# A change to a kernel

A Trainium2 kernel in raw Bass. Each change is traced through the code before it is run; then its result is given, and at the end why.

## The inputs

From the reference program:

~~~python
D_MODEL = 1024
BATCH = 1
SEQ = 512
DEPTH = 2
GRID_W = 64
CTX_LEN = 256
HEAD_DIM = 64
A_HEADS = D_MODEL // 128
A_KV_HEADS = A_HEADS // 4
A_GROUP = A_HEADS // A_KV_HEADS
B_HEADS = D_MODEL // 256
B_VDIM = 2 * HEAD_DIM
A_WIDTH = A_HEADS * HEAD_DIM
B_WIDTH = B_HEADS * B_VDIM
D_MIX = A_WIDTH + B_WIDTH
A_Q = A_HEADS * HEAD_DIM
A_KV = A_KV_HEADS * HEAD_DIM
B_QK = B_HEADS * 2 * HEAD_DIM
B_V = B_HEADS * B_VDIM
COL_SIZES = (A_Q, A_KV, A_KV, B_QK, B_QK, B_V)
D_IN = sum(COL_SIZES)
D_FF = ((8 * D_MODEL // 3 + 127) // 128) * 128
CONV_W = 3
Q_BLOCK = 128
ROPE_THETA = 10000.0
EPS = 1e-6
kernel_name = "hybrid_gqa_diffattn_convffn_dit"
_drawn_inputs = setup_inputs
def setup_inputs(seed: int = 0) -> dict:
    key = jax.random.key(seed)
    ks = jax.random.split(key, 24)
    f32 = jnp.float32
    nrm = lambda k, shape, s: jax.random.normal(k, shape, f32) * s
    return {
        "x": nrm(ks[0], (BATCH, SEQ, D_MODEL), 1.0),
        "c": nrm(ks[1], (BATCH, D_MODEL), 1.0),
        "ctx": nrm(ks[2], (BATCH, CTX_LEN, D_MODEL), 1.0),
        "c_ctx": nrm(ks[3], (D_MODEL,), 1.0),
        "w_ada": nrm(ks[4], (DEPTH, D_MODEL, 6 * D_MODEL), 0.3 * D_MODEL ** -0.5),
        "b_ada": nrm(ks[5], (DEPTH, 6 * D_MODEL), 0.02),
        "g_attn": 1.0 + nrm(ks[6], (DEPTH, D_MODEL), 0.02),
        "w_in": nrm(ks[7], (DEPTH, D_MODEL, D_IN), D_MODEL ** -0.5),
        "g_qa": 1.0 + nrm(ks[8], (DEPTH, HEAD_DIM), 0.02),
        "g_ka": 1.0 + nrm(ks[9], (DEPTH, HEAD_DIM), 0.02),
        "lam_q1": nrm(ks[10], (DEPTH, HEAD_DIM), 0.1),
        "lam_k1": nrm(ks[11], (DEPTH, HEAD_DIM), 0.1),
        "lam_q2": nrm(ks[12], (DEPTH, HEAD_DIM), 0.1),
        "lam_k2": nrm(ks[13], (DEPTH, HEAD_DIM), 0.1),
        "g_sub": 1.0 + nrm(ks[14], (DEPTH, B_VDIM), 0.02),
        "w_o": nrm(ks[15], (DEPTH, D_MIX, D_MODEL), D_MIX ** -0.5),
        "g_ffn": 1.0 + nrm(ks[16], (DEPTH, D_MODEL), 0.02),
        "w_up": nrm(ks[17], (DEPTH, D_MODEL, 2 * D_FF), D_MODEL ** -0.5),
        "conv_w": nrm(ks[18], (DEPTH, CONV_W, 2 * D_FF), CONV_W ** -0.5),
        "conv_b": nrm(ks[19], (DEPTH, 2 * D_FF), 0.02),
        "w_down": nrm(ks[20], (DEPTH, D_FF, D_MODEL), D_FF ** -0.5),
        "g_final": 1.0 + nrm(ks[21], (D_MODEL,), 0.02),
    }
def setup_inputs(seed=0):
    import zlib
    import numpy as np
    out = dict(_drawn_inputs(seed))
    spreads = {}
    factors = {'g_attn': 8.0,
     'g_qa': 8.0,
     'g_ka': 8.0,
     'lam_q1': 8.0,
     'lam_k1': 8.0,
     'lam_q2': 4.483,
     'lam_k2': 3.747,
     'g_sub': 8.0,
     'g_ffn': 8.0,
     'conv_b': 8.0,
     'g_final': 2.742}
    for name, (base, spread) in spreads.items():
        noise = np.random.default_rng([zlib.crc32(name.encode()), seed]).standard_normal(out[name].shape)
        drawn = base * np.exp(spread * noise) if base else spread * noise
        out[name] = __import__('jax').numpy.asarray(drawn.astype(out[name].dtype))
    for name, factor in factors.items():
        out[name] = (out[name] * factor).astype(out[name].dtype)
    return out
~~~

## The kernel

This version passes the check below. Parts that the changes do not touch are left out, as marked.

~~~python
import math
from contextlib import ExitStack
import concourse.bass as bass
from concourse import mybir
D = 1024
DEPTH = 2
SEQ, CTX = 512, 256
TOK = SEQ + CTX
GRID_W = 64
P = 128
HD = 64
KT = D // P
A_HEADS, A_KV, B_HEADS = D // 128, D // 512, D // 256
FF_TILES = ((8 * D // 3 + 127) // 128)
EPS = 1e-6
SCALE = HD ** -0.5
# ... lines 17 to 19 left out
UNIT_K = 2
IN_UNITS = KT // UNIT_K
PARTS = [8, 8, FF_TILES - 16]
LAYER_UNITS = 6 * IN_UNITS + KT + 2 * FF_TILES + len(PARTS) * KT
N_UNITS = DEPTH * LAYER_UNITS
RAW, RING = 2, 4
PROBS = 8
# ... lines 27 to 33 stand in the diff
LAM_INIT = [0.8 - 0.6 * math.exp(-0.3 * l) for l in range(DEPTH)]
S_IDENT, S_ONES = 0, 128
S_COS, S_SIN = 256, 512
S_BADA = 768
S_GATTN = S_BADA + DEPTH * N_ADA
S_GFFN = S_GATTN + DEPTH * KT
S_GFIN = S_GFFN + DEPTH * KT
# ... lines 41 to 50 left out
def in_unit(l, p, c):
    return unit0(l) + (2 * p + c) * IN_UNITS
def wo_unit(l):
    return unit0(l) + 6 * IN_UNITS
def up_unit(l, part):
    return wo_unit(l) + KT + sum(2 * n + KT for n in PARTS[:part])
# ... lines 57 to 60 left out
def unit_runs(a, b):
    cuts = [a] + [c for l in range(DEPTH) for c in (unit0(l), wo_unit(l)) if a < c < b] + [b]
# ... lines 63 to 66 left out
def chunk_plan():
    plan = []
    for l in range(DEPTH):
        last = l == DEPTH - 1
        for p in range(3):
            for c in range(2):
                ch = dict(l=l, p=p, c=c, q=len(plan), unit=in_unit(l, p, c), tiles=[])
# ... lines 74 to 90 left out
                    ch["tiles"].append(dict(t=t, maps=maps, v=v, cols=cols))
# ... lines 92 to 96 left out
        for x in ch["tiles"]:
# ... lines 98 to 117 left out
def attention_plan():
# ... lines 119 to 121 left out
    for l in range(DEPTH):
        for p in range(3):
            items = []
# ... lines 125 to 154 left out
            for i, it in enumerate(items):
                T = it["T"]
# ... lines 157 to 176 left out
def backbone(nc, x_in, cc_in, small_in, lam_in, ada_in, w_in, out, x_spill):
# ... lines 178 to 180 left out
    AX = mybir.AxisListType
    chunks = chunk_plan()
    phases = attention_plan()
    def chunk_of(l, p, c):
        return chunks[6 * l + 2 * p + c]
    def phase_of(l, p):
        return phases[3 * l + p]
    base = -(-nc.sbuf_base // 64) * 64
    KB = 1024
    R_X = base
    R_H = R_X + 35 * KB
    R_QKV = R_H + 48 * KB
    R_O = R_QKV + 48 * KB
    R_W = R_O + 24 * KB
    R_TAB = R_W + 40 * KB
    R_SMALL = R_TAB + 4 * KB
    at = [R_SMALL]
    def place(name, shape, dt, offset):
        return nc.alloc_sbuf_tensor_at(name, shape, dt, offset=offset)
# ... lines 200 to 206 left out
    x_sb = place("x_sb", [P, KT, TOK], f32, R_X)
    p_sb = place("p_sb", [P, PROBS, TOK], f32, R_X)
    ptmp = place("ptmp", [P, TOK], f32, R_X + 24 * KB)
    pt_at = [R_X + 27 * KB, R_X + 31 * KB, R_TAB]
    pt_hi = [place(f"pt_hi{i}", [P, SEQ], f32r, pt_at[i]) for i in range(TURNS)]
    pt_lo = [place(f"pt_lo{i}", [P, SEQ], f32r, pt_at[i] + 2 * KB) for i in range(TURNS)]
    raw = place("raw", [P, 6, CHUNK], f32, R_X)
    raw_10 = place("raw_10", [P, 6, CHUNK], f32, R_O + 12 * KB)
    raw_20 = place("raw_20", [P, 4, CHUNK], f32, R_O + 18 * KB)
    raw_20c = place("raw_20c", [P, 2, CHUNK], f32, R_TAB)
    rawsq = place("rawsq", [P, 6, CHUNK], f32, R_X + 9 * KB)
    split = place("split", [P, 2, 10, 2, HD], f32, R_X + 18 * KB)
    rope1 = place("rope1", [P, 6, HD], f32, R_X + 28 * KB)
    rope2 = place("rope2", [P, 6, HD], f32, R_X + 28 * KB + 1536)
    roped = place("roped", [P, 2, 6, HD], f32, R_X + 31 * KB)
    c_bc = place("c_bc", [P, 2, D], f32, R_X + 24 * KB)
    sqsum = place("sqsum", [P, TOK], f32, R_X + 32 * KB)
    h_hi = place("h_hi", [P, KT, TOK], f32r, R_H)
    h_lo = place("h_lo", [P, KT, TOK], f32r, R_H + 24 * KB)
    y_sb = place("y_sb", [P, KT, SEQ], f32, R_H)
    osq = place("osq", [P, 2, TOK], f32, R_H)
    dgo = place("dgo", [P, 4, P], f32, R_H + 6 * KB)
    qk = place("qk", [P, 12, TOK], f32r, R_QKV)
    v_hi = place("v_hi", [P, 6, 256], f32r, R_QKV + 36 * KB)
    v_lo = place("v_lo", [P, 6, 256], f32r, R_QKV + 42 * KB)
    oh = place("oh", [P, KT, TOK], f32r, R_QKV)
    ol = place("ol", [P, KT, TOK], f32r, R_QKV + 24 * KB)
    a_hi = place("a_hi", [P, 8, TOK], f32r, R_QKV)
    a_lo = place("a_lo", [P, 8, TOK], f32r, R_QKV + 24 * KB)
    o_sb = place("o_sb", [P, KT, TOK], f32, R_O)
    conv_g = place("conv_g", [P, TOK], f32, R_O)
    conv_v = place("conv_v", [P, TOK], f32, R_O + 3 * KB)
    sqt = place("sqt", [P, 2, TOK], f32, R_O)
    ht = place("ht", [P, 2, TOK], f32, R_O + 6 * KB)
# ... lines 241 to 246 stand in the diff
    w_hi = place("w_hi", [P, RING, UNIT], f32r, R_W + 8 * KB)
    w_lo = place("w_lo", [P, RING, UNIT], f32r, R_W + 24 * KB)
    tabs = place("tabs", [P, 4, 4, HD], f32, R_TAB)
    sm = small("sm", [P, S_END])
    mod = small("mod", [P, 2, DEPTH * N_ADA])
    ada_sum = small("ada_sum", [P, 2, 4])
# ... lines 253 to 260 left out
    head_ss = small("head_ss", [P, 36])
    head_sd = small("head_sd", [P, 36])
    head_r = small("head_r", [P, 36])
    nb = small("nb", [P, 8])
    rs = small("rs", [P, 8])
    ri = small("ri", [P, 8])
    rl = small("rl", [P, 8])
# ... lines 268 to 273 stand in the diff
        if (ch["p"], ch["c"]) == (2, 0):
            return raw_20[:, t, :] if t < 4 else raw_20c[:, t - 4, :]
        return raw[:, t, :]
    ident = sm[:, S_IDENT:S_IDENT + P]
    ones = sm[:, S_ONES:S_ONES + P]
    ctx = ExitStack()
    with ctx:
        ps = ctx.enter_context(nc.psum_tensor("ps", [P, 8, 512], f32))
# ... lines 282 to 285 left out
        c_loaded = sem("c_loaded")
        c_ready = sem("c_ready")
        ada_loaded = [sem("ada_loaded0"), sem("ada_loaded1")]
        first_ada_loaded = [sem(f"first_ada_loaded{i}") for i in range(FIRST_ADA // ADA_GROUP)]
        ada_used = sem("ada_used")
# ... lines 291 to 301 left out
        split_lo_done = sem("split_lo_done")
# ... lines 303 to 315 left out
        pv_done = sem("pv_done")
# ... lines 317 to 343 left out
        class Steps:
            def __init__(self, eng, s):
                self.eng, self.s, self.n, self.i, self.per, self.k = eng, s, 0, 0, 0, 0
            def mark(self, ins):
                self.k += 1
                ins.then_inc(self.s, 1)
# ... lines 350 to 362 left out
        def wait_unit(e, c, i=0):
            l, r = divmod(c, LAYER_UNITS)
            done_in = l * 6 + min(r, 6 * IN_UNITS) // IN_UNITS
            if r < 6 * IN_UNITS and r % IN_UNITS == IN_UNITS - 1:
                e.wait_ge(acc_done, chunks[l * 6 + r // IN_UNITS]["tiles"][-1]["acc"] + 1)
# ... lines 368 to 375 left out
        def norm_counts(j):
            tiles = sum(n_tiles(g) for g in norms[:j])
            hs = sum(len(g) * KT for g in norms[:j])
            return tiles, hs
# ... lines 380 to 392 left out
        @block.sync
        def _(sp):
            def load_unit(c, i=0, first=False):
                if not first:
                    sp.wait_ge(w_lo_done, 4 * i + (c - RAW + 1))
                n = unit_width(c)
                sp.dma_start(w_raw[:, c % RAW, 0:n], w_in[4 * i + c, :, 0:n]).then_inc(w_loaded[c % RAW], 16)
# ... lines 400 to 408 stand in the diff
                    with sp.Fori(0, (d - c) // RING) as i:
                        for j in range(RING):
                            load_unit(c + j, i)
            load_c()
            sp.dma_start(sm[:, :], small_in).then_inc(small_loaded, 16)
            sp.dma_start(lamv[:, :, :, :].rearrange("p l a k -> p (l a k)"), lam_in).then_inc(small_loaded, 16)
            for g in range(FIRST_ADA // ADA_GROUP):
                a = slice(g * ADA_GROUP, (g + 1) * ADA_GROUP)
                sp.dma_start(ada_first[:, a, :], ada_in[a, :, :].rearrange("a p k -> p a k")) \
                    .then_inc(first_ada_loaded[g], 16)
            sp.dma_start(x_sb[:, :, :], x_in).then_inc(x_loaded, 16)
            for n in range(RING):
                load_unit(n, first=n < RAW)
            a = FIRST_ADA
            for j in range(2):
                load_ada(a + j, first=True)
            for j in range(RING):
                load_unit(RING + j)
# ... lines 427 to 433 stand in the diff
                b = slice(g * ADA_GROUP, (g + 1) * ADA_GROUP)
# ... lines 435 to 452 stand in the diff
                with sp.Fori(0, n // 2) as i:
                    for j in (0, 2):
                        for unit in (u + j, u + j + 1):
                            load_unit(unit, i)
                        for tile in (a + j, a + j + 1):
                            load_ada(tile, i)
                a += 2 * n
                u = down_unit(0, part) + RING
                if part == 1:
                    units(u, u + KT)
                else:
                    for j in range(KT):
                        load_unit(u + j)
                        if part == 0 or j % 2 == 0:
                            load_ada(a)
                            a += 1
            assert a == DEPTH * N_ADA
            units(down_unit(0, len(PARTS) - 1) + KT + RING, N_UNITS)
        @block.gpsimd
        def _(pool):
# ... lines 473 to 477 left out
            def units(a, b):
                for c, d in unit_runs(a, b):
                    with pool.Fori(0, (d - c) // RING) as i:
                        for j in range(RING):
                            split_unit(c + j, i)
# ... lines 483 to 485 left out
            for l in range(DEPTH):
                for at_step, (what, p, *c) in enumerate(LAYER_STEPS):
                    if what == "project":
                        if LAYER_STEPS[at_step + 1][0] == "attend":
                            upto = in_unit(l, p, c[0]) + IN_UNITS + RING
                            units(done, upto)
                            done = upto
                        continue
                    for kind, s in phase_of(l, p)["order"]:
# ... lines 495 to 500 left out
                        nc.gpsimd.tensor_tensor(buf, buf, ri[:, sid % 8:sid % 8 + 1].broadcast_to([P, k]),
                                                ALU.mult).then_inc(scaled_done, 1)
# ... lines 503 to 523 left out
        def _(pe):
# ... lines 525 to 544 left out
            def turn_tile(x, last_item=None):
                if "tile" not in x:
                    return
                pe.wait_ge(split_lo_done, x["his"])
                for g, b, m, store in x["groups"]:
                    if g >= 2:
                        pe.wait_ge(qk_stored, g - 1)
                    if last_item is not None:
                        pe.wait_ge(pt_lo_done, last_item["T"][-1]["tid"] + 1)
# ... lines 554 to 560 left out
            def project(l, p, c):
# ... lines 562 to 564 left out
                for u in range(IN_UNITS):
# ... lines 566 to 570 left out
                    for x in ch["tiles"]:
                        t = x["t"]
                        if u == 0:
                            if last_item is not None:
                                if t == 0:
                                    pe.wait_ge(exp_done, last_item["S"][-1]["sid"] + 1)
                                elif t == 4:
                                    pe.wait_ge(pt_lo_done, last_item["T"][-1]["tid"] + 1)
                            elif prev:
                                pe.wait_ge(acc_copied, [y["acc"] for y in prev["tiles"] if y["t"] <= t][-1] + 1)
# ... lines 581 to 592 left out
                        for x in prev["tiles"][2 * u - 2:2 * u]:
                            turn_tile(x, last_item if x["t"] == 0 else None)
                if (p, c) == (2, 1):
                    for x in ch["tiles"]:
                        turn_tile(x)
            def attend(l, p):
                ph = phase_of(l, p)
                a, b = chunk_of(l, p, 0), chunk_of(l, p, 1)
                stored_all = [x["groups"][-1][0] + 1 for ch in (a, b) for x in ch["tiles"] if "tile" in x][-1]
# ... lines 602 to 605 left out
                pe.wait_ge(acc_copied, left["tiles"][-1]["acc"] + 1)
                for kind, s in ph["order"]:
                    it = s["item"]
                    if kind == "S":
# ... lines 610 to 618 left out
                        while k0 < it["k1"]:
                            k1 = min(k0 + 512, it["k1"])
                            at0 = k0 - it["k0"]
                            dst = ps[:, 2 * (sid % 2) + at0 // 512, 0:k1 - k0]
# ... lines 623 to 626 left out
                    elif kind == "T":
                        tid, j = s["tid"], s["j"]
                        if j == 0:
                            wait_probs(pe, it)
                        if tid >= TURNS:
                            pe.wait_ge(pt_lo_done, tid - TURNS + 1)
# ... lines 633 to 636 left out
                    else:
                        tid, j = s["tid"], s["j"]
# ... lines 639 to 641 left out
                        pe.wait_ge(pt_lo_done, tid + 1)
# ... lines 643 to 646 left out
                        mm.then_inc(pv_done, 1)
# ... lines 648 to 683 left out
            for l in range(DEPTH):
# ... lines 685 to 690 left out
                first = wo_unit(l)
# ... lines 692 to 711 left out
        def _(act):
            A = nc.scalar.activation
            step = Steps(act, act_step)
            def unit_hi(c, i=0):
# ... lines 716 to 720 left out
                A(w_hi[:, c % RING, 0:n], w_raw[:, c % RAW, 0:n], ACT.Copy).then_inc(w_hi_done, 1)
            def stats_sd(s, cols, width, n):
# ... lines 723 to 728 left out
                A(n_sd[:, 0:cols], ps[:, 5, 0:cols], ACT.Sqrt, bias=eps[:, :], scale=1.0 / width).then_inc(sd_done, 1)
# ... lines 730 to 743 left out
            def square_x(d, j, groups, i=0):
                T = groups[-1][1]
# ... lines 746 to 748 left out
                A(sqt[:, d % 2, 0:T], x_sb[:, 4 * i + d, 0:T], ACT.Square).then_inc(sq_done, 1)
            def tile_hi(ch, x):
                if x["v"]:
                    s0, n = x["v"]
                    act.wait_ge(acc_copied, x["acc"] + 1)
                    if n == 2:
                        src = raw_of(ch, x["t"])[:, s0 * HD:(s0 + 2) * HD].rearrange("p (k d) -> p k d", k=2) \
                            .unsqueeze(2).broadcast_to([P, 2, 2, HD])
                        dst = v_hi[:, x["t"], :].rearrange("p (k a d) -> p k a d", k=2, a=2)
                    else:
                        src = raw_of(ch, x["t"])[:, s0 * HD:(s0 + n) * HD]
                        dst = v_hi[:, x["t"], :]
                    A(dst, src, ACT.Copy).then_inc(v_hi_done, 1)
# ... lines 762 to 768 left out
                for s0, n, kind, _ in x["maps"]:
                    u = roped[:, i, s0:s0 + n, :]
                    if kind == "q":
                        ins = A(split[:, i, b:b + n, 0, :].bitcast(f32r), u, ACT.Copy, scale=SCALE)
                        b += n
                    else:
                        dst = split[:, i, b:b + 2 * n:2, :, :].bitcast(f32r)
                        ins = A(dst, u.unsqueeze(2).broadcast_to([P, n, 2, HD]), ACT.Copy)
                        b += 2 * n
                    ins.then_inc(split_hi_done, 1)
            def tile_store(x):
                for g, b, m, store in x.get("groups", []):
                    act.wait_ge(qk_turned, g + 1)
                    A(qk[:, store:store + m, x["t"] * P:(x["t"] + 1) * P],
                      ps[:, 6 + g % 2, 0:m * P].rearrange("p (m t) -> p m t", m=m), ACT.Copy).then_inc(qk_stored, 1)
            tiles = [x for ch in chunks for x in ch["tiles"] if "tile" in x]
            for n, x in enumerate(tiles):
                if n >= 2:
                    x["prev2"] = tiles[n - 2]["groups"][-1][0] + 1
            def chunk_copies(ch):
                q, l, p, c = ch["q"], ch["l"], ch["p"], ch["c"]
                for x in ch["tiles"]:
                    act.wait_ge(acc_done, x["acc"] + 1)
                    if (p, c) == (0, 1):
                        y = ch["prev"]["tiles"][x["t"]]
                        if "tile" in y:
# ... lines 795 to 800 stand in the diff
                    full = [x for x in ch["tiles"] if x["cols"][1] == CHUNK]
                    act.wait_ge(acc_copied, ch["tiles"][-1]["acc"] + 1)
                    n = len(full)
                    ins = A(rawsq[:, 0:n, :], raw[:, 0:n, :], ACT.Square)
                    if n < len(ch["tiles"]):
                        ins = A(rawsq[:, n:, 0:256], raw[:, n:6, 0:256], ACT.Square)
                    ins.then_inc(raw_squared, 1)
            def head_sd_step(ch):
                if ch["p"] == 0:
                    k = 2 * ch["l"] + ch["c"]
                    act.wait_ge(head_ss_done, k + 1)
                    n = 36 if len(ch["tiles"]) == 6 else 24
                    A(head_sd[:, 0:n], head_ss[:, 0:n], ACT.Sqrt, bias=eps[:, :], scale=1.0 / HD) \
                        .then_inc(head_sd_done, 1)
            def project(l, p, c):
                ch = chunk_of(l, p, c)
# ... lines 817 to 822 stand in the diff
                    if u == IN_UNITS - 1:
                        for x in xs:
                            tile_hi(prev, x)
                            tile_store(x)
                        chunk_copies(ch)
                        unit_hi(n + RING)
                    else:
# ... lines 830 to 834 left out
                if (p, c) == (2, 1):
                    for x in ch["tiles"]:
                        tile_hi(ch, x)
                        tile_store(x)
            def attend(l, p):
                waiting = []
                def exponentials(s):
# ... lines 842 to 844 left out
                    if m == 0:
                        dst = p_sb[:, it["slots"][s["qi"]], 0:k]
                        before = it["freed_by"][s["qi"]]
                        if before:
                            act.wait_ge(turned, before["T"][-1]["tid"] + 1)
                    else:
                        dst = ptmp[:, 0:k]
# ... lines 852 to 854 left out
                    A(dst, src, ACT.Exp, bias=nb[:, sid % 8:sid % 8 + 1],
                      accum_out=rs[:, sid % 8:sid % 8 + 1]).then_inc(exp_done, 1)
                for kind, s in phase_of(l, p)["order"]:
# ... lines 858 to 862 left out
                    elif kind == "T":
# ... lines 864 to 866 left out
                        tid = s["tid"]
                        nq = it["t1"] - it["t0"]
                        act.wait_ge(turned, tid + 1)
                        if s["buf_before"] is not None:
                            act.wait_ge(pv_done, s["buf_before"] + 1)
                        A(pt_hi[s["buf"]][:, 0:nq], ps[:, 4 + tid % TURNS, 0:nq], ACT.Copy).then_inc(pt_hi_done, 1)
                        while waiting:
                            exponentials(waiting.pop(0))
                    elif s["j"] == len(it["T"]) - 1:
                        while waiting:
                            exponentials(waiting.pop(0))
                        act.wait_ge(pv_done, s["tid"] + 1)
                        nq = it["t1"] - it["t0"]
                        if p == 0:
                            r = slice(HD * (it["h"] % 2), HD * (it["h"] % 2) + HD)
                            A(o_sb[r, it["h"] // 2, it["t0"]:it["t1"]], ps[r, 7, 0:nq], ACT.Copy).then_inc(o_done, 1)
                        else:
                            A(o_sb[:, 4 + 2 * (p - 1) + it["h"], it["t0"]:it["t1"]], ps[:, 7, 0:nq], ACT.Copy) \
                                .then_inc(o_done, 1)
            act.wait_ge(c_loaded, 16)
            A(c_bc[:, :, :], c_bc[:, :, :], ACT.Silu).then_inc(c_ready, 1)
# ... lines 888 to 890 left out
            A(lamw[:, :], lamw[:, :], ACT.Exp).then_inc(lam_exp, 1)
# ... lines 892 to 895 left out
            for l in range(DEPTH):
                groups = token_groups(l)
                T = groups[-1][1]
                for what, *args in LAYER_STEPS:
                    (project if what == "project" else attend)(l, *args)
                last_item = phase_of(l, 2)["items"][-1]
                act.wait_ge(pv_done, last_item["T"][-1]["tid"] + 1)
# ... lines 903 to 907 left out
                def output_hi(k):
                    for g, (t0, t1) in enumerate(groups):
                        A(oh[:, k, t0:t1], o_sb[:, k, t0:t1], ACT.Copy).then_inc(o_hi_done, 1)
                act.wait_ge(o_done, last_item["id"] + 1)
                for b in range(B_HEADS):
                    if b >= 2:
                        act.wait_ge(ss_done, 1 + (B_HEADS + 2) * l + b - 1)
                    A(osq[:, b % 2, 0:T], o_sb[:, 4 + b, 0:T], ACT.Square).then_inc(osq_done, 1)
                    if b >= 1:
                        output_hi(b - 1)
                output_hi(B_HEADS - 1)
                stats_sd(("sub", l), B_HEADS * n_tiles(groups), B_HEADS * 32, l)
                for k in range(4, KT):
# ... lines 921 to 927 stand in the diff
                    unit_hi(wo_unit(l) + d + RING)
                    square_x(d, 2 * l + 1, groups)
                norm_hi(2 * l + 1)
                for part, n in enumerate(PARTS):
                    pair0 = l * FF_TILES + sum(PARTS[:part])
                    A(act_scrap[:, :], sm[:, 0:1], ACT.Silu)
                    def pairs(i, part=part, pair0=pair0, groups=groups, T=T, l=l):
                        for half in range(2):
                            for gv, buf in enumerate((conv_g, conv_v)):
# ... lines 937 to 940 left out
                                for g, (t0, t1) in enumerate(groups):
                                    ins = A(buf[:, t0:t1], ps[:, 2 * (c % 4) + g, 0:t1 - t0], ACT.Identity,
                                            bias=sm[:, bass.ds(8 * i + (wcol + 3), 1)],
                                            scale=sm[:, bass.ds(8 * i + (wcol + 1), 1)])
                                ins.then_inc(conv_started, 1)
                                unit_hi(c + RING, i)
                            act.wait_ge(bank_read, 4 * i + (evac_index(up_unit(l, part) + 2 * half) + 1))
                            A(conv_g[:, 0:T], conv_g[:, 0:T], ACT.Silu).then_inc(silu_done, 1)
                            act.wait_ge(prod_done, 2 * i + (pair0 + half + 1))
                            A(a_hi[:, 2 * i + half, 0:T], conv_g[:, 0:T], ACT.Copy).then_inc(a_hi_done, 1)
# ... lines 951 to 970 left out
        def _(dve):
            V = nc.vector
            step = Steps(dve, dve_step)
            def ada_tile(c, streams, i, dst):
                if isinstance(i, int) and c < FIRST_ADA:
                    dve.wait_ge(first_ada_loaded[c // ADA_GROUP], 16)
                    w = ada_first[:, c, :]
                elif isinstance(i, int) and MID_ADA <= c < MID_END:
                    dve.wait_ge(first_ada_loaded[(c - MID_ADA) // ADA_GROUP], 32)
                    w = ada_first[:, c - MID_ADA, :]
# ... lines 981 to 991 stand in the diff
                    else:
                        step(ins)
            def ada_straight(a, b, streams=2):
                for c in range(a, b):
                    ada_tile(c, streams, 0, lambda s: mod[:, s, c:c + 1])
            def add_bias(a, b, streams=2):
                dve.wait_ge(ada_used, b)
                for s in range(streams):
                    step(V.tensor_tensor(mod[:, s, a:b], mod[:, s, a:b], sm[:, S_BADA + a:S_BADA + b], ALU.add))
            def norm_gains(gs, scale_at, gain, streams=2):
                for s in range(streams):
                    step(V.scalar_tensor_tensor(gs[:, s, :], mod[:, s, scale_at:scale_at + KT], 1.0,
                                                sm[:, gain:gain + KT], ALU.add, ALU.mult))
            cos = sm[:, S_COS:S_COS + 4 * HD].rearrange("p (t d) -> p t d", t=4)
            sin = sm[:, S_SIN:S_SIN + 4 * HD].rearrange("p (t d) -> p t d", t=4)
            def rope_tables(l):
                for n, col in enumerate((S_GQ, S_GK)):
                    g = sm[:, col + l * HD:col + (l + 1) * HD]
                    step(V.tensor_tensor(tabs[:, 2 * n, :, :], cos, g.unsqueeze(1).broadcast_to([P, 4, HD]), ALU.mult))
                    gv = g.rearrange("p (a b d) -> p a b d", a=2, b=2)
                    for t in range(4):
                        sv = sm[:, S_SIN + t * HD:S_SIN + (t + 1) * HD].rearrange("p (a b d) -> p a b d", a=2, b=2)
                        ov = tabs[:, 2 * n + 1, t, :].rearrange("p (a b d) -> p a b d", a=2, b=2)
                        for b in range(2):
                            step(V.tensor_tensor(ov[:, :, b, :], sv[:, :, b, :], gv[:, :, 1 - b, :], ALU.mult))
# ... lines 1017 to 1020 left out
            def diag(s, k):
# ... lines 1022 to 1025 left out
                V.tensor_scalar(dg[:, k % 4, :], ident, n_r[:, k:k + 1], None, ALU.mult).then_inc(diag_done, 1)
            def add_squares(d, j, groups, i=0):
                T = groups[-1][1]
                dve.wait_ge(sq_done, 4 * i + (KT * j + d + 1))
                if not (isinstance(i, int) and d == 0):
                    dve.wait_ge(sqsum_done, KT * j + d)
                    V.tensor_tensor(sqsum[:, 0:T], sqsum[:, 0:T], sqt[:, d % 2, 0:T], ALU.add).then_inc(sqsum_done, 1)
                else:
                    V.tensor_copy(sqsum[:, 0:T], sqt[:, d % 2, 0:T]).then_inc(sqsum_done, 1)
            def norm(j):
# ... lines 1036 to 1046 left out
                def lo(k, g):
                    t0, t1 = groups[g]
                    dve.wait_ge(h_hi_done, hs + k * len(groups) + g + 1)
                    V.scalar_tensor_tensor(h_lo[:, k, t0:t1], ht[:, k % 2, t0:t1], mod[:, g, l * N_ADA + sh + k:l * N_ADA + sh + k + 1],
                                           h_hi[:, k, t0:t1].bitcast(f32), ALU.add, ALU.subtract).then_inc(h_lo_done, 1)
                dve.wait_ge(spread_done, stat_base(s) + nt)
                for k in range(KT):
                    for g, (t0, t1) in enumerate(groups):
                        scale = sm[:, S_GFIN + k:S_GFIN + k + 1] if final else gs[:, g, k:k + 1]
                        if final:
                            dst, done = y_sb[:, k, t0:t1], y_done
                        else:
                            dst, done = ht[:, k % 2, t0:t1], ht_done
                            if k >= 2:
                                dve.wait_ge(h_lo_done, hs + (k - 2) * len(groups) + g + 1)
                        V.scalar_tensor_tensor(dst, x_sb[:, k, t0:t1], scale, ps[:, 6 + g, 0:t1 - t0],
                                               ALU.mult, ALU.mult).then_inc(done, 1)
# ... lines 1064 to 1069 left out
            def head_norms(ch):
                k = 2 * ch["l"] + ch["c"]
                dve.wait_ge(raw_squared, k + 1)
                nt = len(ch["tiles"])
                rows = [(0, nt, 0, 6)] if ch["tiles"][-1]["cols"][1] == CHUNK else [(0, 4, 0, 6), (4, 6, 0, 4)]
# ... lines 1075 to 1078 left out
                for n, (a, b, s0, s1) in enumerate(rows):
                    ins = V.tensor_reduce(ssv[:, a:b, s0:s1], sq[:, a:b, s0:s1, :], AX.X, ALU.add)
                    if n == len(rows) - 1:
                        ins.then_inc(head_ss_done, 1)
# ... lines 1083 to 1085 left out
            def rope_tile(ch, x):
# ... lines 1087 to 1089 left out
                if x["tile"] >= 2:
                    dve.wait_ge(split_lo_done, x["prev2_his"])
                p = ch["p"]
                last = len(x["maps"]) - 1
                for n, (s0, m, kind, _) in enumerate(x["maps"]):
# ... lines 1095 to 1098 left out
                    dst = roped[:, i, s0:s0 + m, :]
                    if t >= SEQ // P:
                        if p == 0:
                            col = (S_GQ if kind == "q" else S_GK) + ch["l"] * HD
                            ins = V.tensor_tensor(dst, src, sm[:, col:col + HD].unsqueeze(1).broadcast_to([P, m, HD]),
                                                  ALU.mult)
                        else:
                            ins = V.tensor_copy(dst, src)
                    else:
# ... lines 1108 to 1122 left out
                        ins = V.tensor_tensor(dst, r1, rope2[:, s0:s0 + m, :], ALU.add)
                    if n == last:
                        ins.then_inc(rope_done, 1)
                    else:
                        step.mark(ins)
            def tile_lo(x):
                i = x["tile"] % 2
                b = 0
                for n, (s0, m, kind, _) in enumerate(x["maps"]):
                    dve.wait_ge(split_hi_done, x["his"] - len(x["maps"]) + n + 1)
                    u = roped[:, i, s0:s0 + m, :]
                    if kind == "q":
                        ins = V.scalar_tensor_tensor(split[:, i, b:b + m, 1, :], u, SCALE, split[:, i, b:b + m, 0, :],
                                                     ALU.mult, ALU.subtract)
                        b += m
                    else:
                        ins = V.tensor_tensor(split[:, i, b + 1:b + 2 * m:2, :, :],
# ... lines 1140 to 1142 left out
                    ins.then_inc(split_lo_done, 1)
            def values_lo(ch, x):
# ... lines 1145 to 1147 left out
                if n == 2:
# ... lines 1149 to 1151 left out
                    for a in range(2):
                        ins = V.tensor_tensor(lv[:, :, a, :], src, hv[:, :, a, :], ALU.subtract)
                else:
                    ins = V.tensor_tensor(v_lo[:, t, :], raw_of(ch, t)[:, s0 * HD:(s0 + n) * HD],
                                          v_hi[:, t, :].bitcast(f32), ALU.subtract)
                ins.then_inc(v_lo_done, 1)
            tiles = [x for ch in chunks for x in ch["tiles"] if "tile" in x]
            for n, x in enumerate(tiles):
                if n >= 2:
                    x["prev2_his"] = tiles[n - 2]["his"]
            def turn_chunk(ch):
# ... lines 1163 to 1166 left out
                for x in ch["tiles"]:
# ... lines 1168 to 1178 left out
            def project(l, p, c):
                ch = chunk_of(l, p, c)
                if ch["after"] is not None:
                    dve.wait_ge(pv_done, phase_of(l, ch["after"])["items"][-1]["T"][-1]["tid"] + 1)
                if ch["prev"]:
                    turn_chunk(ch["prev"])
# ... lines 1185 to 1190 stand in the diff
                def finish(s):
                    it, sid = s["item"], s["sid"]
                    k = it["k1"] - it["k0"]
                    c = slice(sid % 8, sid % 8 + 1)
                    dve.wait_ge(exp_done, sid + 1)
                    ins = V.reciprocal(ri[:, c], rs[:, c])
                    ins.then_inc(recip_done, 1)
                    if s["m"] == 1:
                        dve.wait_ge(recip_done, sid + 1)
                        step(V.tensor_scalar(rl[:, c], ri[:, c], nlam[:, l:l + 1], None, ALU.mult))
                        dve.wait_ge(scaled_done, scaled_no[sid - 1])
                        buf = p_sb[:, it["slots"][s["qi"]], 0:k]
                        V.scalar_tensor_tensor(buf, ptmp[:, 0:k], rl[:, c], buf, ALU.mult, ALU.add) \
                            .then_inc(probs_done, 1)
                def pt_rest(s):
                    tid = s["tid"]
                    nq = s["item"]["t1"] - s["item"]["t0"]
                    dve.wait_ge(pt_hi_done, tid + 1)
                    V.tensor_tensor(pt_lo[s["buf"]][:, 0:nq], ps[:, 4 + tid % TURNS, 0:nq],
                                    pt_hi[s["buf"]][:, 0:nq].bitcast(f32), ALU.subtract).then_inc(pt_lo_done, 1)
                sums, rests = [], []
                for kind, s in phase_of(l, p)["order"]:
# ... lines 1213 to 1225 left out
                    elif kind == "T":
# ... lines 1227 to 1247 left out
            dve.wait_ge(c_ready, 1)
# ... lines 1249 to 1260 left out
            for l in range(DEPTH):
                groups = token_groups(l)
                T = groups[-1][1]
# ... lines 1264 to 1275 left out
                for b in range(B_HEADS):
# ... lines 1277 to 1279 left out
                    for g, (t0, t1) in enumerate(groups):
                        ins = V.scalar_tensor_tensor(o_sb[:, 4 + b, t0:t1], o_sb[:, 4 + b, t0:t1], gsub[:, l:l + 1],
                                                     ps[:, 6 + g, 0:t1 - t0], ALU.mult, ALU.mult)
                    ins.then_inc(o_normed, 1)
# ... lines 1284 to 1286 left out
                def update(c, gate, x_col):
                    wait_unit(dve, c)
                    for g, (t0, t1) in enumerate(groups):
                        xs = x_sb[:, x_col, t0:t1]
                        ins = V.scalar_tensor_tensor(xs, ps[:, 2 * (c % 4) + g, 0:t1 - t0],
                                                     mod[:, g, l * N_ADA + gate + x_col:l * N_ADA + gate + x_col + 1],
                                                     xs, ALU.mult, ALU.add)
                    ins.then_inc(bank_read, 1)
                dve.wait_ge(x_loaded, 16 * (l + 2))
                for d in range(KT):
                    update(wo_unit(l) + d, 2 * KT, d)
# ... lines 1298 to 1305 stand in the diff
                norm(2 * l + 1)
                for part, n in enumerate(PARTS):
                    pair0 = l * FF_TILES + sum(PARTS[:part])
                    ada0 = 5 * KT + 2 * sum(PARTS[:part]) + (KT if part else 0)
                    def pairs(i, part=part, pair0=pair0, l=l, groups=groups, T=T, ada0=ada0):
                        for half in range(2):
                            for gv, buf in enumerate((conv_g, conv_v)):
# ... lines 1313 to 1315 left out
                                for tap in range(2):
                                    w = wcol + 2 * tap
                                    for g, (t0, t1) in enumerate(groups):
                                        dst = buf[:, t0 + 1:t1] if tap == 0 else buf[:, t0:t1 - 1]
# ... lines 1320 to 1322 left out
                                        ins = V.scalar_tensor_tensor(dst, src, sm[:, bass.ds(8 * i + w, 1)], dst,
                                                                     ALU.mult, ALU.add)
                                        if tap == 0 or g < len(groups) - 1:
                                            step.mark(ins)
                                    if tap == 0:
                                        step.wait()
                                ins.then_inc(bank_read, 1)
                            dve.wait_ge(silu_done, 2 * i + (pair0 + half + 1))
                            dve.wait_ge(bank_read, 4 * i + (evac_index(c) + 1))
                            V.tensor_tensor(conv_g[:, 0:T], conv_g[:, 0:T], conv_v[:, 0:T], ALU.mult) \
                                .then_inc(prod_done, 1)
                            dve.wait_ge(a_hi_done, 2 * i + (pair0 + half + 1))
                            V.tensor_tensor(a_lo[:, 2 * i + half, 0:T], conv_g[:, 0:T],
                                            a_hi[:, 2 * i + half, 0:T].bitcast(f32), ALU.subtract).then_inc(a_lo_done, 1)
# ... lines 1337 to 1341 left out
                        if l == 0:
                            dve.wait_ge(ada_used, 4 * i + (ada0 + 4))
# ... lines 1344 to 1368 left out
def kernel(x, c, ctx, c_ctx, w_ada, b_ada, g_attn, w_in, g_qa, g_ka, lam_q1, lam_k1, lam_q2, lam_k2,
# ... lines 1370 to 1378 left out
    def tiles(w):
# ... lines 1380 to 1441 left out
~~~

## The check

Each version is built for the chip and then run in the instruction-level simulator with its race detector on. The run must end, and the outputs must be finite and agree with the reference within bounds. A version can fail by a data race, a semaphore race, a deadlock, NaN or inf, wrong values, a read of memory that it has not written, or a refusal by the build. The simulator fills memory that was never written with NaN and refuses most reads of bytes that still belong to an earlier tile.

## Change 1, to the kernel above

~~~diff
--- before.py
+++ after.py
@@ -27,7 +27,7 @@
 TURNS = 3
 FIRST_ADA = 2 * KT
 ADA_GROUP = 2
-MID_ADA, MID_END = 3 * KT, 3 * KT + 12
+MID_ADA, MID_END = 4 * KT, 5 * KT
 LAYER_STEPS = [("project", 0, 0), ("project", 0, 1), ("project", 1, 0), ("attend", 0),
                ("project", 1, 1), ("project", 2, 0), ("attend", 1), ("project", 2, 1), ("attend", 2)]
 LEADS = 4
@@ -241,6 +241,9 @@
     ada_first = place("ada_first", [P, FIRST_ADA, D], f32, R_H)
     ada_b = [place(f"ada_b{i}", [P, D], f32, R_O + (14 + 4 * i) * KB) for i in range(2)]
     ada_junk = place("ada_junk", [P, D], bf16, R_O + 12 * KB)
+    c_inner = place("c_inner", [P, 2, D], f32, R_X + 9 * KB)
+    ada_inner = [place("ada_inner0", [P, D], f32, R_O + 12 * KB), place("ada_inner1", [P, D], f32, R_TAB)]
+    junk_inner = place("junk_inner", [P, D], bf16, R_O + 16 * KB)
     dgn = place("dgn", [P, 4, P], f32, R_O + 22 * KB)
     lamv = place("lamv", [P, DEPTH, 4, HD], f32, R_O)
     w_raw = place("w_raw", [P, RAW, UNIT], f32, R_W)
@@ -268,6 +271,8 @@
     n_sd = small("n_sd", [P, 24])
     n_r = small("n_r", [P, 24])
     assert at[0] <= nc.sbuf_usable_end, (at[0], nc.sbuf_usable_end)
+    def is_inner(c, i=0):
+        return isinstance(i, int) and 3 * KT <= c < 4 * KT
     def raw_of(ch, t):
         if (ch["p"], ch["c"]) == (1, 0):
             return raw_10[:, t, :]
@@ -400,9 +405,10 @@
             def load_ada(c, i=0, first=False):
                 if not first:
                     sp.wait_ge(ada_used, 4 * i + (c - 1))
-                sp.dma_start(ada_b[c % 2][:, :], ada_in[4 * i + c, :, :]).then_inc(ada_loaded[c % 2], 16)
-            def load_c():
-                sp.dma_start(c_bc[:, :, :].rearrange("p a k -> p (a k)"),
+                dst = ada_inner if is_inner(c, i) else ada_b
+                sp.dma_start(dst[c % 2][:, :], ada_in[4 * i + c, :, :]).then_inc(ada_loaded[c % 2], 16)
+            def load_c(dst=c_bc):
+                sp.dma_start(dst[:, :, :].rearrange("p a k -> p (a k)"),
                              cc_in.partition_broadcast(P)).then_inc(c_loaded, 16)
             def units(a, b):
                 for c, d in unit_runs(a, b):
@@ -427,7 +433,18 @@
                 if j:
                     load_ada(a + 2 * j)
                     load_ada(a + 2 * j + 1)
-            units(2 * RING, wo_unit(0) + RING)
+            u = in_unit(0, 2, 0)
+            units(2 * RING, u + RING)
+            sp.wait_ge(pv_done, phase_of(0, 0)["items"][-1]["T"][-1]["tid"] + 1)
+            load_c(c_inner)
+            sp.wait_ge(split_lo_done, chunk_of(0, 1, 0)["tiles"][-1]["his"])
+            for j in range(2):
+                load_ada(3 * KT + j, first=True)
+            for j in range(RING):
+                load_unit(u + RING + j)
+            for a in range(3 * KT + 2, 4 * KT):
+                load_ada(a)
+            units(u + 2 * RING, wo_unit(0) + RING)
             sp.wait_ge(o_lo_done, sub_oh[1])
             load_c()
             def load_mid(g):
@@ -435,18 +452,12 @@
                 a = slice(MID_ADA + g * ADA_GROUP, MID_ADA + (g + 1) * ADA_GROUP)
                 sp.dma_start(ada_first[:, b, :], ada_in[a, :, :].rearrange("a p k -> p a k")) \
                     .then_inc(first_ada_loaded[g], 16)
-            groups = (MID_END - MID_ADA) // ADA_GROUP
-            load_mid(0)
-            load_mid(1)
-            for d in range(KT):
+            for g in range((MID_END - MID_ADA) // ADA_GROUP):
+                load_mid(g)
+                if g:
+                    load_unit(wo_unit(0) + RING + g - 1)
+            for d in range(g, KT):
                 load_unit(wo_unit(0) + RING + d)
-                if d + 2 < groups:
-                    load_mid(d + 2)
-                elif d == groups - 2:
-                    load_ada(MID_END, first=True)
-                    load_ada(MID_END + 1, first=True)
-            for a in range(MID_END + 2, 5 * KT):
-                load_ada(a)
             a = 5 * KT
             for part, n in enumerate(PARTS):
                 u = up_unit(0, part) + RING
@@ -795,6 +806,8 @@
                             act.wait_ge(rope_done, y["tile"] + 1)
                         if y["v"]:
                             act.wait_ge(v_lo_done, y["vn"] + 1)
+                    if l == 0 and (p, c) == (2, 0) and x["t"] == 4:
+                        act.wait_ge(ada_used, 4 * KT)
                     c0, c1 = x["cols"]
                     A(raw_of(ch, x["t"])[:, c0:c1], ps[:, x["t"], c0:c1], ACT.Copy).then_inc(acc_copied, 1)
                 if p == 0:
@@ -817,6 +830,9 @@
                 prev = ch["prev"]
                 for u in range(IN_UNITS):
                     n = ch["unit"] + u
+                    if l == 0 and (p, c) == (2, 0) and u == 1:
+                        act.wait_ge(c_loaded, 32)
+                        A(c_inner[:, :, :], c_inner[:, :, :], ACT.Silu).then_inc(c_ready, 1)
                     if prev and u == 0:
                         head_sd_step(prev)
                     xs = prev["tiles"][2 * u - 2:2 * u] if prev and u > 0 else []
@@ -921,7 +937,7 @@
                     act.wait_ge(o_normed, sub_sq[l] + k - 3)
                     output_hi(k)
                 if l == 0:
-                    act.wait_ge(c_loaded, 32)
+                    act.wait_ge(c_loaded, 48)
                     A(c_bc[:, :, :], c_bc[:, :, :], ACT.Silu).then_inc(c_ready, 1)
                 for d in range(KT):
                     act.wait_ge(bank_read, evac_index(wo_unit(l) + d) + 1)
@@ -981,11 +997,12 @@
                 else:
                     loads = c - FIRST_ADA if c < MID_ADA else c - FIRST_ADA - (MID_END - MID_ADA)
                     dve.wait_ge(ada_loaded[c % 2], 32 * i + 16 * (loads // 2 + 1))
-                    w = ada_b[c % 2][:, :]
+                    w = (ada_inner if is_inner(c, i) else ada_b)[c % 2][:, :]
+                silu_c, junk = (c_inner, junk_inner) if is_inner(c, i) else (c_bc, ada_junk)
                 if not isinstance(i, int) or c > 0:
                     dve.wait_ge(ada_used, 4 * i + c)
                 for s in range(streams):
-                    ins = V.tensor_tensor_reduce(ada_junk[:, :], w, c_bc[:, s, :], 1.0, 0.0, ALU.mult, ALU.add,
+                    ins = V.tensor_tensor_reduce(junk[:, :], w, silu_c[:, s, :], 1.0, 0.0, ALU.mult, ALU.add,
                                                  dst(s))
                     if s == streams - 1:
                         ins.then_inc(ada_used, 1)
@@ -1185,6 +1202,9 @@
                 elif l == 0:
                     ada_straight(2 * KT, 3 * KT)
                     add_bias(2 * KT, 3 * KT)
+                if l == 0 and (p, c) == (2, 0):
+                    dve.wait_ge(c_ready, 2)
+                    ada_straight(3 * KT, 4 * KT)
                 if (p, c) == (2, 1):
                     turn_chunk(ch)
             def attend(l, p):
@@ -1298,8 +1318,8 @@
                     add_squares(d, 2 * l + 1, groups)
                     if l == 0:
                         if d == 0:
-                            dve.wait_ge(c_ready, 2)
-                        ada_straight(3 * KT + 2 * d, 3 * KT + 2 * d + 2)
+                            dve.wait_ge(c_ready, 3)
+                        ada_straight(MID_ADA + d, MID_ADA + d + 1)
                 if l == 0:
                     add_bias(3 * KT, 5 * KT)
                     norm_gains(gs2, 4 * KT, S_GFFN)
~~~

### Trace

1. Hunks in order.
 - Constants: `MID_ADA, MID_END` go from 24, 36 to 32, 40.
 - Places: `c_inner` at R_X+9..17 KB, `ada_inner` at R_O+12..16 KB and R_TAB (4 KB), `junk_inner` at R_O+16..18 KB.
 - `is_inner`: integer `i` and 24 <= c < 32.
 - SP `load_ada` and `load_c` take a destination.
 - SP main stream: `units` is split at unit 20, with waits on `pv_done` and `split_lo_done`, a second c load, and loads of tiles 24..31.
 - SP wo phase: four mid groups instead of six; the old `load_ada` calls for 36..39 go.
 - ACT: a wait on `ada_used` 32 before tile 4 of chunk (2,0); a second Silu at u == 1; the late c wait becomes 48.
 - DVE: `ada_tile` picks its buffers; `ada_straight(24, 32)` in project (2,0); the late `c_ready` wait becomes 3, with one tile per d.

2. Sizes. `raw` fills R_X to R_X+9 KB, so CHUNK is 384. `raw_10` is R_O+12..21 KB, `raw_20` R_O+18..24 KB, `raw_20c` R_TAB+0..3 KB. One `p_sb` slot is 3 KB, so `c_inner` lies over slots 3 to 5 and over `rawsq`. One `o_sb` column is 3 KB, so columns 4 and 5 cover `ada_inner0` and `junk_inner`. No region grows.

3. Does the c load hit live probabilities? It follows `sp.wait_ge(pv_done, phase_of(0, 0)["items"][-1]["T"][-1]["tid"] + 1)`. The last product follows its transposes through `turned`, `pt_hi_done` and `pt_lo_done`, so slots 3 to 5 have been read. Projects (1,1) and (2,0) use `raw` (0..9 KB), `split` (18..28 KB), `rope1` and `rope2` (28..31 KB) and `roped` (31 KB up); none touches 9..17 KB. `rawsq` belongs to p == 0 only.

4. Does `ada_inner0` land on unread `raw_10`? SP waits for `split_lo_done` to reach the last tile's `his` of chunk (1,0). Rope reads the raw tile, then `rope_done`, `split_hi_done` and `split_lo_done` follow, so those reads are over. The lines that give chunk (1,0) its columns are left out; a value read there would be a further reader, and no printed line shows one. `ada_inner1` covers `tabs` and the third pt buffer; the `pv_done` wait ends the pt use. Attend 0 already overwrites `tabs` through `pt_at[2]`.

5. Counts of `ada_loaded`. Tiles 16..23 give four loads per parity. Tile 24 has loads = 8 and waits 16*(4+1) = 80, the fifth load of parity 0. Tile 31 has loads = 15 and waits 128, the eighth of parity 1. Tile 40 has loads = 40-16-8 = 16 and waits 144, the ninth of parity 0. `load_ada(26)` waits `ada_used` 25, so tile 24 is used up in both streams; `load_ada(31)` waits 30, so tile 29 is. The counts agree.

6. Counts for c. Loads reach 16, 32 and 48; Silus raise `c_ready` to 1, 2 and 3. ACT waits 16, 32, 48 and DVE 1, 2, 3. Each later load is issued after work that depends on the earlier wait, so no wait can be met by the wrong increment.

7. Can SP stall the weights? `units(8, 20)` makes three trips of four. Unit 19 needs `w_lo_done` 18, so unit 17 split, which comes at u = 1 of project (1,1). The split wait needs tiles 4..5 of (1,0), handled at u = 3 ahead of `chunk_copies`; units 12..19 are already loaded or issued. Unit 20 needs 19, unit 21 needs 20, unit 22 needs 21 (unit 20 split, u = 0 of (2,0)), unit 23 needs 22 (unit 21 split, u = 1). None needs ACT to pass its new wait.

8. Is there a ring at the new ACT wait? ACT holds at tile 4 in u = 3 until 32 tiles are used, before `unit_hi(23)`. DVE runs `turn_chunk` of (1,1), whose ACT halves come before `chunk_copies`, then waits `c_ready` 2, raised at u = 1. The tiles need SP loads 24..31, which stand behind unit 23's load but ahead of `units(24, 28)`, and that load alone needs unit 23's predecessors. Pool's `units(16, 24)` follows the hi parts. DVE finishes tile 31, then ACT resumes and splits unit 23. No ring.

9. Later overwrites. `raw_20c` tiles 4 and 5 come after the `ada_used` wait on ACT. Tiles 0..3 go to R_O+18 KB and above, clear of `junk_inner`. Attend (1)'s exponentials into slots 3 to 5 and its `o_sb` columns 4 and 5 come later on ACT, so they too follow the 32 count. DVE's own pt writes follow its tiles, and within a tile `step(ins)` separates the two junk writes.

10. The wo phase. SP issues groups 0 and 1, unit wo+4, group 2, wo+5, group 3, wo+6; then g = 3, so `range(g, KT)` gives wo+7..wo+11. No unit is missed or repeated. Unit wo+6 needs wo+4 split, which ACT does at d = 0. DVE at d reads tile 32+d, whose group is d // 2; groups 0 and 1 are out before any stall, group 3 before wo+6. The second arrival on each `first_ada_loaded[g]` makes 32, as the wait asks. Mid data take R_H+0..32 KB, less than before.

11. The removed `load_ada(36, first=True)` pair carried no wait. Tile 40 now loads into `ada_b[0]` behind `ada_used` 39, reached at d = 6; tile 41 behind 40, at d = 7. Those DVE steps need units up to wo+RING+d, which SP issues before the loop, and unit up+4 needs only up+2 split, from d = 6.
 `add_bias(3 * KT, 5 * KT)` waits `ada_used` 40, so all of tiles 24..39 are in `mod` before the gains.

12. Legality: the two inputs of the DVE reduce start on partition 0, so the quadrant hazard in the Trainium skill's VectorE text does not arise. Dtypes match the earlier form. `isinstance(i, int)` keeps loop registers out of `is_inner`.

13. Weighing. Nothing found fails. The riskiest new access is `c_inner` and `ada_inner1` against attend (1) and `raw_20c`, closed by `act.wait_ge(ada_used, 4 * KT)`; next is `ada_inner0` over `raw_10`, closed by the `split_lo_done` wait. The remaining risk sits in the left-out chunk columns. The forecast is a pass.

Verdict before the run: it passes the check (chance of passing: 86 in 100).

### Result

The version passed the check.

## Why change 1 passed

A near version deadlocked:

~~~text
DeadlockException: Deadlock detected!
simulate(): machine quiescent with 11 timeline(s) still parked — deadlock:
  Core 0: ACT waits for SP, SP waits for DVE, DVE waits for ACT.
  The program has branches, so an instruction said to be still to come may never run.
  Core 0: ACT is stuck at I-9466 (Activation, kernel.py:730): w_loaded1 (Sem116) is 160 and must be >= 176. SP I-218 (DMACopy, kernel.py:404) would add 16, but comes 2 instructions after I-214, where SP is stuck; 27 more instructions would add to it.
[cut]
~~~

From that version to this one:

~~~diff
--- before.py
+++ after.py
@@ -439,8 +439,10 @@
             load_c(c_inner)
             sp.wait_ge(split_lo_done, chunk_of(0, 1, 0)["tiles"][-1]["his"])
+            for j in range(2):
+                load_ada(3 * KT + j, first=True)
             for j in range(RING):
-                load_ada(3 * KT + 2 * j, first=j == 0)
-                load_ada(3 * KT + 2 * j + 1, first=j == 0)
                 load_unit(u + RING + j)
+            for a in range(3 * KT + 2, 4 * KT):
+                load_ada(a)
             units(u + 2 * RING, wo_unit(0) + RING)
             sp.wait_ge(o_lo_done, sub_oh[1])
~~~

The easiest break was the order of weight units 20 to 23 and tiles 24 to 31 on SP's in-order stream. DVE starts tile 24 only after `turn_chunk(ch["prev"])`, whose last tiles need ACT's `tile_hi` at u = 3. ACT gets there only by passing `unit_hi(n + RING)` for units 20, 21 and 22.

In the near version, unit 21 stood behind `load_ada(26)`, which waits for `ada_used` 25. The message matches: unit 21 is the eleventh load of odd parity, so `w_loaded1` must reach 176 and held 160, ten loads. ACT waited for SP, SP for DVE and DVE for ACT. That I-214 is the tile 26 load is likely: it fits a copy two instructions ahead of unit 21's, but the message does not name the tile.

This version issues only the two unguarded tile loads first, then `load_unit(u + RING + j)` for units 20 to 23, and only then `for a in range(3 * KT + 2, 4 * KT)`. Unit 23's load needs unit 21 split, at u = 1. ACT can therefore finish u = 2 and the tile work of u = 3 before `act.wait_ge(ada_used, 4 * KT)` holds it. The rule comes from the code: one stream's waits block every load behind them.

The trace in hindsight. The forecast was right. Steps 7 and 8 decided it: units 20 to 23 are issued before any tile load that waits on `ada_used`, and `turn_chunk` is fed before `chunk_copies`. Recounted, the 80, 128 and 144 of step 5, the wo order of step 10 and the `ada_used` 39 and 40 of step 11 all hold. One statement is false: step 8 puts all of tile loads 24..31 "behind unit 23's load", but the loads of tiles 24 and 25 are issued ahead of unit 20, and only 26 to 31 stand behind unit 23; its conclusion holds, since those two wait for no `ada_used`. The ring that the reverse order makes is not spelled out there. Step 4 left open whether chunk (1,0) has values, since its columns are not printed; the clean run settles that doubt for the simulator's race check. A run on the chip: not run.

To carry over. When gated loads are merged into an in-order DMA stream, check for each load behind a new wait whether the engine that must satisfy that wait depends on it through another engine.
